# A change to a kernel

A Trainium2 kernel in raw Bass for eight cores. Each change is traced through the code before it is run; then its result is given, and at the end why.

## The inputs

From the reference program:

~~~python
D_MODEL = 1024
BATCH = 4
SEQ = 8192
DEPTH = 2
NORM_EPS = 1e-5
N_EVEN = (DEPTH + 1) // 2
N_ODD = DEPTH // 2
POOL_WINDOWS = (2, 4, 8, 16)
N_POOL_GROUPS = len(POOL_WINDOWS)
POOL_WIDTH = D_MODEL
POOL_GC = POOL_WIDTH // N_POOL_GROUPS
CONV_WIDTH = D_MODEL
CONV_K = 3
EVEN_WIDTH = POOL_WIDTH + CONV_WIDTH
EVEN_IN = POOL_WIDTH + 3 * CONV_WIDTH + EVEN_WIDTH
HEAD_DIM = 64
N_HEADS = D_MODEL // HEAD_DIM
N_KV_HEADS = 2
GROUP = N_HEADS // N_KV_HEADS
ATTN_WIDTH = N_HEADS * HEAD_DIM
KV_WIDTH = N_KV_HEADS * HEAD_DIM
ODD_IN = ATTN_WIDTH + 2 * KV_WIDTH + ATTN_WIDTH
WINDOW = 128
Q_BLOCK = 128
ROPE_THETA = 500000.0
ROT_DIMS = HEAD_DIM // 4
def setup_inputs(seed: int = 0) -> dict:
    key = jax.random.key(seed)
    ks = jax.random.split(key, 16)
    nrm = jax.random.normal
    f32 = jnp.float32
    x = nrm(ks[0], (BATCH, SEQ, D_MODEL), f32)
    positions = jnp.broadcast_to(jnp.arange(SEQ, dtype=jnp.int32), (BATCH, SEQ))
    norm_g = 1.0 + 0.02 * nrm(ks[1], (DEPTH, D_MODEL), f32)
    w_in_even = nrm(ks[2], (N_EVEN, D_MODEL, EVEN_IN), f32) * D_MODEL ** -0.5
    w_pool = nrm(ks[3], (N_EVEN, N_POOL_GROUPS, POOL_GC, POOL_GC), f32) * POOL_GC ** -0.5
    pool_scale = 1.0 + 0.02 * nrm(ks[4], (N_EVEN, POOL_WIDTH), f32)
    conv_w = nrm(ks[5], (N_EVEN, CONV_K, CONV_WIDTH), f32) * CONV_K ** -0.5
    w_out_even = nrm(ks[6], (N_EVEN, EVEN_WIDTH, D_MODEL), f32) * EVEN_WIDTH ** -0.5
    w_in_odd = nrm(ks[7], (N_ODD, D_MODEL, ODD_IN), f32) * D_MODEL ** -0.5
    b_in_odd = 0.02 * nrm(ks[8], (N_ODD, ODD_IN), f32)
    attn_sinks = nrm(ks[9], (N_ODD, N_HEADS), f32)
    w_out_odd = nrm(ks[10], (N_ODD, ATTN_WIDTH, D_MODEL), f32) * ATTN_WIDTH ** -0.5
    b_out_odd = 0.02 * nrm(ks[11], (N_ODD, D_MODEL), f32)
    final_norm_g = 1.0 + 0.02 * nrm(ks[12], (D_MODEL,), f32)
    return {"x": x, "positions": positions, "norm_g": norm_g,
            "w_in_even": w_in_even, "w_pool": w_pool, "pool_scale": pool_scale,
            "conv_w": conv_w, "w_out_even": w_out_even,
            "w_in_odd": w_in_odd, "b_in_odd": b_in_odd, "attn_sinks": attn_sinks,
            "w_out_odd": w_out_odd, "b_out_odd": b_out_odd,
            "final_norm_g": final_norm_g}
~~~

## The kernel

This version passes the check below. Parts that the changes do not touch are left out, as marked.

~~~python
from contextlib import ExitStack
import numpy as np
import concourse.bass as bass
import concourse.mybir as mybir
from concourse.bass_utils import run_bass_kernel_spmd
F32 = mybir.dt.float32
BF16 = mybir.dt.bfloat16
I32 = mybir.dt.int32
AF = mybir.ActivationFunctionType
ALU = mybir.AluOpType
AX = mybir.AxisListType
NCORES = 8
# ... lines 13 to 24 left out
TILE_BLOCKS = [list(range(4 * i, 4 * i + 4)) for i in range(7)] + [[28], [29, 30, 31, 32]]
# ... lines 26 to 29 left out
NT1 = 8
NB1 = 32
# ... lines 32 to 36 left out
C_BZ = 57
C_INVF = 65
C_NEG = 66
C_MHALF = 67
C_KV = 68
NCST = 70
R_BOUT = 0
R_FG = 1024
NROW = 2048
# ... lines 46 to 48 left out
W1_K, W1_V, W1_Q, W1_Z, W1_O = 0, 1, 2, 10, 18
class Signal:
# ... lines 51 to 58 left out
    def inc(self, key):
        self.n += self.step
        self.at[key] = self.n
        return self.sem, self.step
    def of(self, key):
# ... lines 64 to 78 stand in the diff
    + ["xk%d" % i for i in range(2)]
)
def layer0_steps():
    steps = []
    first = TILE_BLOCKS[0]
    for pair in (first[:2], first[2:], ["h"]):
        for what in ("n0s", "n0y", "n0T"):
            steps += [(what, 0, b) for b in pair]
    late = []
    for i, blocks in enumerate(TILE_BLOCKS):
# ... lines 89 to 97 left out
        rest = nxt[2:]
# ... lines 99 to 101 left out
        for st, b in enumerate(blocks):
# ... lines 103 to 107 left out
            if rest_T:
                steps.append(rest_T.pop(0))
            if st >= 2:
                steps.append(("n1T", i, blocks[st - 2]))
            if st >= 1:
                steps.append(("n1y", i, blocks[st - 1]))
        steps += rest_T
        late = [[("n1s", i, blocks[-1])] + ([("n1T", i, blocks[-2])] if len(blocks) > 1 else [])
                + [("n1y", i, blocks[-1])], [("n1T", i, blocks[-1])]]
        if not nxt:
            for part in late:
# ... lines 119 to 171 stand in the diff
            orders[eng].append((now + lag, no, (name, i, j)))
    return {eng: [step for _, _, step in sorted(steps)] for eng, steps in orders.items()}
def build():
    sig = {name: Signal() for name in COMPUTE}
    sig.update({name: Signal(16) for name in DMAS})
    bank_of = {}
    write_program(sig, bank_of)
    return write_program(sig, bank_of)
def custom_ap(ap, dims):
    return type(ap)(tensor=ap.tensor, offset=ap.offset, ap=dims)
def write_program(sig, bank_of):
    nc = bass.Bass("TRN2", target_bir_lowering=False)
    stack = ExitStack()
    for name, s in sig.items():
        s.bind(stack.enter_context(nc.semaphore("s_" + name)))
    mm = sig["mm"]
# ... lines 188 to 199 left out
    rowc_d = din("rowc", [128, NROW])
# ... lines 201 to 204 left out
    y1_d = nc.dram_tensor("y1d", [NB0, 128, 1024], BF16, kind="Internal").ap()
    q_d = nc.dram_tensor("qd", [2, 128, 8, 512], BF16, kind="Internal").ap()
    tab_d = nc.dram_tensor("tabd", [24, TL], F32, kind="Internal").ap()
    def sbuf(where, name, shape, dt):
        return where.enter_context(nc.sbuf_tensor(name, shape, dt))
# ... lines 210 to 216 stand in the diff
    frs = sbuf(stack, "frs", [128, 32], F32)
    a0 = ExitStack()
    we = sbuf(a0, "we", [128, 48, 1024], BF16)
# ... lines 220 to 226 left out
    SW = [sbuf(a0, "SW%d" % i, [128, 512], F32) for i in range(2)]
# ... lines 228 to 235 left out
    a1 = ExitStack()
    w1 = sbuf(a1, "w1", [128, 26, 1024], BF16)
    yL = sbuf(a1, "yL", [128, 2, 4, 8, 128], BF16)
    tq = sbuf(a1, "tq", [128, 2, 512], F32)
    tk = sbuf(a1, "tk", [32, 2, 512], F32)
    rt = sbuf(a1, "rt", [128, 4, 512], F32)
# ... lines 242 to 248 stand in the diff
    nm = sbuf(a1, "nm", [128, 2, 16], F32)
    dm = sbuf(a1, "dm", [128, 2, 16], F32)
    es = sbuf(a1, "es", [128, 2, 16], F32)
    mx = sbuf(a1, "mx", [128, 2, 4], F32)
    den = sbuf(a1, "den", [128, 4, 4], F32)
    P = sbuf(a1, "P", [128, 2, 2, 8, 128], BF16)
    PF = sbuf(a1, "PF", [128, 2, 8, 128], BF16)
    PU = sbuf(a1, "PU", [128, 2, 8, 128], BF16)
    PL = sbuf(a1, "PL", [128, 2, 8, 128], BF16)
# ... lines 258 to 269 stand in the diff
        return cst[:, i:i + 1]
    def we_chunk(kind, idx, part):
        if kind == "B":
            return we[:, 4 * idx + part, :]
        return we[:, 32 + 8 * part + idx, :]
# ... lines 275 to 280 left out
    order = [(s[0][1], s[2]) for s in l0 if s[0] in ("n0s", "n1s")]
    for no, who in enumerate(order):
# ... lines 283 to 290 left out
    def unit_free(i, k):
        no = unit_no(i, k) - 2
# ... lines 293 to 301 left out
    def layer0_done(e):
        for b in range(25, 33):
            e.wait_ge(*sig["hs%d" % (b % 8)].of(b))
        e.wait_ge(*sig["ys1"].of(31))
        e.wait_ge(*sig["ys0"].of(32))
        e.wait_ge(*sig["ybf"].of(("1", 32)))
        e.wait_ge(*sig["bmul"].of((LAST0, 7)))
        e.wait_ge(*sig["abig"].of(last_unit))
        e.wait_ge(*sig["wtail"].of(last_unit))
# ... lines 311 to 313 left out
    def _(e):
        e.dma_start(out=cst[:], in_=cst_d).then_inc(*sig["cstd"].inc(0))
        e.dma_start(out=SU[0][:, 0:264].bitcast(I32), in_=pos16).then_inc(*sig["posd"].inc(0))
        def load_x(b):
            if b != "h" and b >= 8:
                e.wait_ge(*sig["ybf"].of(("1", b - 8)))
                if b > 8:
                    e.wait_ge(*sig["hs%d" % (b % 8)].of(b - 8))
            if b == 7:
                e.wait_ge(*sig["ybf"].of(("0", "h")))
            e.dma_start(out=h[:, hslot[b], :], in_=x_ext[HIST + 128 * b:HIST + 128 * b + 128, :]).then_inc(
                *sig["x%d" % hslot[b]].inc(b))
        for b in TILE_BLOCKS[0]:
            load_x(b)
        e.dma_start(out=h[0:16, 7, :], in_=x_ext[0:16, :]).then_inc(*sig["xh"].inc(0))
# ... lines 329 to 334 stand in the diff
                e.wait_ge(*sig["resid"].of((0, b, 1)))
                e.dma_start(out=h1_d[128 * (b - 1):128 * b, :], in_=h[:, hslot[b], :]).then_inc(
                    *sig["hs%d" % hslot[b]].inc(b))
            if what == "n1T":
                e.wait_ge(*sig["y1d"].of(b))
                e.dma_start(out=y1_d[b], in_=y1s[:, b % 2, :]).then_inc(*sig["ys%d" % (b % 2)].inc(b))
            if (what, i, b) == ("unit",) + last_unit:
                e.wait_ge(*mm.of(("z",) + last_unit))
                e.dma_start(out=vec[:], in_=vec_d).then_inc(*sig["vecd"].inc(0))
# ... lines 344 to 346 left out
                for st in range(4):
                    e.wait_ge(*sig["ys%d" % ((1 + st) % 2)].of(1 + st))
                    e.dma_start(out=yL[:, 0, st, :, :].rearrange("p k t -> p (k t)"), in_=y1_d[1 + st]).then_inc(
# ... lines 350 to 382 left out
        for what, i, j in l1["SP"]:
# ... lines 384 to 426 left out
    def _(e):
# ... lines 428 to 447 left out
        def transposes(key, ends, src, banks):
            b = claim(banks, key, *ends)
            p = ps[:, b, :].bitcast(BF16)
            for kc in range(8):
                r = e.transpose(out=p[:, kc * 128:(kc + 1) * 128], in_=src[:, kc * 128:(kc + 1) * 128], identity=identb[:])
            r.then_inc(*mm.inc(key))
        e.wait_ge(*sig["ident"].of(0))
        for what, i, b in l0:
# ... lines 456 to 463 left out
            elif what in ("n0T", "n1T"):
                ly = what[1]
# ... lines 466 to 512 left out
            if what == "op":
                st = TILE_BLOCKS[i].index(b)
# ... lines 515 to 528 left out
        def proj1(key, w, src, n, ends):
            b = claim(proj_bank(), key, *ends)
            wk = w.rearrange("p (k n) -> p k n", k=8)
            for kc in range(8):
                r = e.matmul(out=ps[:, b, 0:n], lhsT=wk[:, kc, :], rhs=src(kc), start=kc == 0, stop=kc == 7)
            r.then_inc(*mm.inc(key))
        def y_tile(i):
            if i < 0:
                return lambda kc: yL[:, 1, 0, kc, :]
            return lambda kc: yL[:, i % 2, :, kc, :]
        arrived = set()
        for what, i, j in layer1_tensor_order():
            n = 128 if i < 0 else 512
            if what in "kqv" and i >= 0 and i not in arrived:
                arrived.add(i)
                for st in range(4):
                    e.wait_ge(*sig["yl%d" % (4 * (i % 2) + st)].of(4 * i + st))
            if what == "k":
                if i < 0:
                    e.wait_ge(*sig["wl2"].of("w1"))
                    e.wait_ge(*sig["yl4"].of(-1))
                proj1(("kl", i), w1[:, W1_K, :], y_tile(i), n, [("kcp", i)])
            if what == "q":
                if i == 0 and j in (0, 4):
                    e.wait_ge(*sig["wl%d" % (3 + j // 4)].of("w1"))
                proj1(("ql", i, j), w1[:, W1_Q + j, :], y_tile(i), n, [("rt", (i, j)) if j < 2 else ("qcp", (i, j))])
# ... lines 555 to 561 stand in the diff
                for st in range(1 if i < 0 else 4):
                    for kc in range(8):
                        lhs = yL[:, 1, 0, kc, :] if i < 0 else yL[:, i % 2, st, kc, :]
# ... lines 565 to 571 stand in the diff
                    e.wait_ge(*(sig["kcy"].of((t - 1, 0)) if t else sig["kad"].of(-1)))
                    e.wait_ge(*sig["kad"].of(t))
                pr = (4 * i + j) % 2
                b = claim([2 * pr, 2 * pr + 1], ("sc", i, j), ("pexp", (i, j)))
                for c2 in range(2):
# ... lines 577 to 587 stand in the diff
                    e.wait_ge(*sig["pu"].of((i, j // 2)))
                    e.wait_ge(*sig["pl"].of((i, j // 2)))
                if st == 0 and j == 0:
                    e.wait_ge(*sig["vd"].of(t))
                    e.wait_ge(*(sig["kcy"].of((t - 1, 1)) if t else sig["vd"].of(-1)))
                b = claim([5], ("pv", i, j), ("nrm", (i, j)))
                for c2 in range(2):
                    for kv in range(2):
                        hh = 4 * (j % 2) + 2 * c2 + kv
                        o = 128 * (2 * c2 + kv)
                        e.matmul(out=ps[:, b, o:o + 65], lhsT=PU[:, u, hh, :], rhs=vaug[:, t % 2, st, kv, :], start=True,
                                 stop=False)
# ... lines 600 to 605 stand in the diff
            if what == "op":
                if i == 0 and j == 0:
                    e.wait_ge(*sig["wl7"].of("w1"))
# ... lines 609 to 618 stand in the diff
        def act(out, in_, func, **kw):
            return e.activation(out=out, in_=in_, func=func, **kw)
        e.wait_ge(*sig["cstd"].of(0))
        e.wait_ge(*sig["ropd"].of("sin"))
        act(SU[0][:, 0:264], SW[0][:, 0:264], AF.Sin).then_inc(*sig["tsin"].inc("sin"))
        act(SU[1][:, 0:264], SW[0][:, 0:264], AF.Sin, scale=-1.0).then_inc(*sig["tsin"].inc("nsin"))
        e.wait_ge(*sig["ropd"].of("cos"))
        act(SW[1][:, 0:264], SZ[0][:, 0:264], AF.Sin).then_inc(*sig["tsin"].inc("cos"))
        e.wait_ge(*sig["tsin"].of("cos"))
# ... lines 628 to 630 left out
        for what, i, b in l0:
            if what in ("n0s", "n1s"):
                ly = what[1]
# ... lines 634 to 645 left out
            if what in ("n0y", "n1y"):
                ly = what[1]
# ... lines 648 to 651 left out
                act(ybuf[0:p, yslot[who], :], h[0:p, hslot[b], :], AF.Copy,
                    scale=rstd[0:p, int(ly), ncol(b):ncol(b) + 1]).then_inc(*sig["ybf"].inc(who))
            if what == "unit":
# ... lines 655 to 658 left out
                if i == 0:
# ... lines 660 to 669 left out
                    hb = bank_of[("hist",) + u]
# ... lines 671 to 677 left out
                if kind == "A":
# ... lines 679 to 682 left out
                    act(SZ[s][:, 0:n], ps[:, bank_of[("z",) + u], 0:n], AF.Silu).then_inc(*sig["silz"].inc(u))
                else:
                    e.wait_ge(*mm.of(("hc",) + u))
                    e.copy(out=SZ[s][:, 0:n], in_=ps[:, bank_of[("hc",) + u], 0:n]).then_inc(*sig["hcp"].inc(u))
                    e.wait_ge(*sig["cu"].of(u))
                    act(SZ[s][:, 0:n], SU[s][:, 2:2 + n], AF.Copy, scale=col(C_CW + 16 + idx)).then_inc(*sig["v0s"].inc(u))
                    e.wait_ge(*mm.of(("zb",) + u))
                    act(SW[s][:, 0:n], ps[:, bank_of[("zb",) + u], 0:n], AF.Silu).then_inc(*sig["silg"].inc(u))
        for what, i, j in l1["ACT"]:
            n = 128 if i < 0 else 512
            if what == "kc":
                e.wait_ge(*mm.of(("kl", i)))
                if i >= 0:
                    e.wait_ge(*sig["kad"].of(i - 1))
                act(Kc[:, 0:n], ps[:, bank_of[("kl", i)], 0:n], AF.Identity, bias=col(C_BK)).then_inc(*sig["kcp"].inc(i))
            if what == "qc":
                e.wait_ge(*mm.of(("ql", i, j)))
                if i >= 1:
# ... lines 701 to 717 stand in the diff
                    e.wait_ge(*mm.of(("pt", i - 2, j // 2)))
                b = bank_of[("sc", i, j)]
                for c2 in range(2):
                    for kv in range(2):
                        hh = 4 * (j % 2) + 2 * c2 + kv
                        r = act(P[:, i % 2, j // 2, hh, :], ps[:, b + c2, 128 * kv:128 * kv + 128], AF.Exp, scale=0.125,
                                bias=nm[:, i % 2, 4 * j + 2 * c2 + kv:4 * j + 2 * c2 + kv + 1])
                r.then_inc(*sig["pexp"].inc((i, j)))
                if j == 3:
                    e.wait_ge(*sig["dm"].of(i))
                    if i >= 2:
# ... lines 729 to 736 stand in the diff
            if what == "fs":
                e.wait_ge(*sig["resid"].of((1, i, 1)))
                if i >= 1:
# ... lines 740 to 749 stand in the diff
            return e.tensor_tensor(out=out, in0=a, in1=b, op=op)
        def stt(out, a, s, b, op0, op1):
# ... lines 752 to 759 stand in the diff
        def mark(ins, key=None):
            step[0] += 1
            k = key or step[0]
            ins.then_inc(*sig["ropd"].inc(k))
            e.wait_ge(*sig["ropd"].of(k))
        posi = SU[0][:, 0:264].bitcast(I32)
        ki = SU[1][:, 0:264].bitcast(I32)
        ang, tmp, cs = SZ[0][:, 0:264], SZ[1][:, 0:264], SW[0][:, 0:264]
# ... lines 768 to 780 left out
        for what, i, b in l0:
            if what in ("n0T", "n1T"):
                ly = what[1]
# ... lines 784 to 802 left out
            if what == "unit":
# ... lines 804 to 853 left out
                else:
                    e.wait_ge(*sig["hcp"].of(u))
                    e.wait_ge(*mm.of(("gc",) + u))
                    tt(SU[s][:, 2:2 + n], ps[:, bank_of[("gc",) + u], 0:n], SZ[s][:, 0:n], ALU.mult).then_inc(
                        *sig["cu"].inc(u))
                    e.wait_ge(*sig["cu"].of(u))
                    e.wait_ge(*sig["v0s"].of(u))
                    e.wait_ge(*sig["chead"].of(u))
                    stt(SZ[s][:, 0:n], SU[s][:, 1:1 + n], col(C_CW + 8 + idx), SZ[s][:, 0:n], ALU.mult, ALU.add).then_inc(
                        *sig["v1"].inc(u))
                    e.wait_ge(*sig["v1"].of(u))
                    stt(SZ[s][:, 0:n], SU[s][:, 0:n], col(C_CW + idx), SZ[s][:, 0:n], ALU.mult, ALU.add).then_inc(
                        *sig["v2"].inc(u))
                    e.wait_ge(*sig["silg"].of(u))
                    e.wait_ge(*mm.of(("gb",) + u))
                    tt(SW[s][:, 0:n], ps[:, bank_of[("gb",) + u], 0:n], SW[s][:, 0:n], ALU.mult).then_inc(*sig["gz"].inc(u))
            if what == "op":
                for nh in range(2):
                    e.wait_ge(*mm.of(("op", 0, b, nh)))
                    e.wait_ge(*sig["ybf"].of(("0", b)))
                    hv = h[:, hslot[b], 512 * nh:512 * nh + 512]
# ... lines 875 to 882 stand in the diff
        e.wait_ge(*sig["init1"].of("ns"))
        for what, i, j in l1["DVE"]:
            if what == "rt":
                ba = bank_of[("ql", i, j)]
# ... lines 887 to 892 left out
                stt(rt[:, 2 * j, :], ps[:, ba, :], col(C_BQ + j), tq[:, j, :], ALU.add, ALU.mult).then_inc(
                    *sig["rt"].inc((i, j, 0)))
                stt(rt[:, 2 * j + 1, :], ps[:, ba, :], col(C_BQ + j), tq[:, 1 - j, :], ALU.add, ALU.mult).then_inc(
                    *sig["rt"].inc((i, j)))
            if what == "kd":
                nb = 1 if i < 0 else 4
                e.wait_ge(*sig["kr"].of(i))
                if i >= 2:
                    e.wait_ge(*mm.of(("sc", 4 * (i - 2) + 3, 3)))
                    e.wait_ge(*sig["kcy"].of((i - 2, 0)))
                for kv in range(2):
                    dst = Kbd[:, 0, 0:1, kv, :] if i < 0 else Kbd[:, i % 2, 1:5, kv, :]
                    e.tensor_scalar(out=dst, in0=Kc[:, 0:128 * nb].rearrange("p (b t) -> p b t", b=nb),
                                    scalar1=col(C_KV + kv), scalar2=None, op0=ALU.mult).then_inc(
                        *sig["kad"].inc(i if kv else (i, "half")))
            if what == "vd":
# ... lines 909 to 912 left out
                else:
                    if i >= 2:
                        e.wait_ge(*mm.of(("pv", 4 * (i - 2) + 3, 3)))
                        e.wait_ge(*sig["kcy"].of((i - 2, 1)))
                    dst = vaug[:, i % 2, 1:5, :, 0:64]
# ... lines 918 to 982 stand in the diff
    def _(e):
        def load(no, key, dst, src):
            e.dma_start(out=dst, in_=src).then_inc(*sig["wl%d" % no].inc(key))
        def four(t, lo):
            return t[:, lo:lo + 4, :].rearrange("p c n -> p (c n)")
        def load0(no):
            if no < 8:
                load(no, 0, four(we, 4 * no), wB[no])
            elif no < 10:
                load(no, 0, four(we, 32 + 4 * (no - 8)), wut[no - 8])
            elif no == 10:
                load(no, 0, y1s[:, :, :].rearrange("p a b -> p (a b)"), wpl)
            elif no < 13:
                load(no, 0, four(we, 40 + 4 * (no - 11)), wzA[no - 11])
# ... lines 997 to 1016 stand in the diff
                ly = what[1]
                p = 16 if b == "h" else 128
                c = ncol(b)
                e.wait_ge(*sig["sq"].of((ly, b)))
                r = rstd[0:p, int(ly), c:c + 1]
                e.tensor_scalar(out=r, in0=ss[0:p, int(ly), c:c + 1], scalar1=EPS, scalar2=None, op0=ALU.add).then_inc(
                    *sig["rs0"].inc((ly, b)))
# ... lines 1024 to 1029 stand in the diff
                n = 128 * nblk(i)
                s = unit_no(i, b) % 2
                if i == 0:
                    while nload[0] < 17 and nload[0] < 4 + 2 * b:
                        load0(nload[0])
# ... lines 1035 to 1037 left out
                if i == 0 and b < 2:
                    for g in range(3):
                        e.wait_ge(*sig["tb%d" % g].of(0))
                if kind == "A":
                    e.wait_ge(*(sig["utail"].of((i - 1, b)) if i else sig["uhist"].of(u)))
                    e.tensor_copy(out=SU[s][:, 0:16], in_=ucar[:, idx, :]).then_inc(*sig["uhead"].inc(u))
                    e.wait_ge(*sig["uhead"].of(u))
                    e.wait_ge(*sig["ucp"].of(u))
# ... lines 1046 to 1069 left out
        for what, i, j in l1["POOL"]:
            if what == "kr":
# ... lines 1072 to 1079 left out
                e.tensor_tensor(out=XP[:, 0:n], in0=XP[:, 0:n], in1=tk[:, 1, 0:n], op=ALU.mult).then_inc(*sig["kb"].inc(i))
                e.wait_ge(*sig["kb"].of(i))
                e.tensor_tensor(out=kr, in0=kr, in1=XP[:, 0:n], op=ALU.add).then_inc(*sig["kr"].inc(i))
            if what == "kcy" and 0 <= i < NT1 - 1:
                e.wait_ge(*sig["kad"].of(i))
                e.wait_ge(*sig["vd"].of(i))
                if i >= 1:
                    e.wait_ge(*mm.of(("sc", 4 * (i - 1), 3)))
                    e.wait_ge(*mm.of(("pv", 4 * (i - 1), 3)))
# ... lines 1089 to 1091 left out
            if what == "qa":
                e.wait_ge(*sig["rt"].of((i, 1)))
                for p in range(2):
                    if i >= 1:
                        e.wait_ge(*sig["qd%d" % p].of(i - 1))
# ... lines 1097 to 1138 stand in the diff
    sub = w[:, cols]
    return np.ascontiguousarray(sub.reshape(8, 128, len(cols)).transpose(1, 0, 2).reshape(128, 8 * len(cols)))
def prepare(inputs):
# ... lines 1142 to 1170 left out
    cst = np.zeros((128, NCST), f)
# ... lines 1172 to 1183 left out
    rowc = np.zeros((128, NROW), f)
# ... lines 1185 to 1227 left out
~~~

## The check

Each version is built for the chip and then run in the instruction-level simulator with its race detector on. The run must end, and the outputs must be finite and agree with the reference within bounds. A version can fail by a data race, a semaphore race, a deadlock, NaN or inf, wrong values, a read of memory that it has not written, or a refusal by the build. The simulator fills memory that was never written with NaN and refuses most reads of bytes that still belong to an earlier tile.

## Change 1, to the kernel above

~~~diff
--- before.py
+++ after.py
@@ -64,15 +64,15 @@
         return self.sem, self.at.get(key, 1)
 COMPUTE = (
     "mm",
-    "sq", "ybf", "foldS", "uhist", "hhist", "ucp", "silz", "hcp", "v0s", "silg", "tsin", "kcp", "qcp", "zb", "th", "pexp",
-    "es", "pf", "fsq", "fsc",
-    "ident", "masku", "ropd", "foldV", "whist", "chist", "yTd", "y1d", "scan", "pcor", "pool", "abig", "cu", "v1", "v2",
-    "gz", "resid", "init1", "hbz", "neg", "cmb", "mx", "nm", "dm", "pu", "den", "rcp", "nrm", "gate", "rt", "vd", "kad",
+    "sq", "ybf", "foldS", "uhist", "hhist", "ucp", "silz", "hcp", "v0s", "silg", "tsin", "kcp", "qcp", "zs", "pexp",
+    "es", "pf", "fsq",
+    "ident", "ropd", "foldV", "whist", "chist", "yTd", "y1d", "scan", "pcor", "pool", "abig", "cu", "v1", "v2",
+    "gz", "resid", "init1", "neg", "cmb", "mx", "nm", "dm", "den", "rcp", "nrm", "gate", "rt", "vd", "kad",
     "idf", "mtri", "rs0", "rs", "uhead", "utail", "wtail", "chead", "ctail", "bmul", "ka", "kb", "kr", "kcy", "qad",
-    "pl", "bias", "zm", "zg", "fin",
+    "pu", "pl", "bout", "fsc", "fin",
 )
 DMAS = (
-    ["cstd", "pcd", "rowd", "vecd", "posd", "xh"] + ["tb%d" % i for i in range(3)] + ["x%d" % i for i in range(8)]
+    ["cstd", "pcd", "rowd", "vecd", "fgd", "posd", "xh"] + ["tb%d" % i for i in range(3)] + ["x%d" % i for i in range(8)]
     + ["wl%d" % i for i in range(15)] + ["hs%d" % i for i in range(8)] + ["ys%d" % i for i in range(2)]
     + ["yl%d" % i for i in range(8)] + ["tq%d" % i for i in range(2)] + ["tk%d" % i for i in range(2)]
     + ["qd%d" % i for i in range(8)] + ["qr%d" % i for i in range(2)]
@@ -119,53 +119,71 @@
                 steps += part
     return steps
 def layer1_tensor_order():
-    fill = [("z", 0, c) for c in range(4, 8)]
-    for i in range(1, NT1):
-        fill += [("k", i, 0), ("q", i, 0), ("q", i, 1), ("v", i, 0)]
-        fill += [("q", i, j) for j in range(2, 8)] + [("z", i, c) for c in range(8)]
     order = [("k", -1, 0), ("v", -1, 0)] + [("q", 0, j) for j in range(6)] + [("k", 0, 0), ("v", 0, 0)]
-    order += [("q", 0, j) for j in range(6, 8)] + [("z", 0, c) for c in range(4)]
-    for n in range(NB1 + 2):
-        a, b, c = (m if 0 <= m < NB1 else None for m in (n, n - 1, n - 2))
-        period = [("sc", a, 0), ("fa", c, 0), ("fill", 0, 0), ("pt", b, 0), ("fill", 0, 0), ("sc", a, 1), ("op", c, 0),
-                  ("pt", b, 1), ("fill", 0, 0), ("pv", b, 0), ("sc", a, 2), ("op", c, 1), ("pv", b, 1), ("fill", 0, 0),
-                  ("sc", a, 3), ("pv", b, 2)] + [("fill", 0, 0)] * (n % 4 < 2) + [("pv", b, 3)]
+    order += [("q", 0, j) for j in range(6, 8)] + [("z", 0, c) for c in range(8)]
+    for n in range(NB1 + 3):
+        t = n // 4 + 1
+        if t >= NT1:
+            fill = []
+        elif n % 2:
+            fill = [("z", t, 2 * (n % 4 - 1) + c) for c in range(4)]
+        else:
+            fill = [("v", t, 0)] if n % 4 else [("k", t, 0)]
+            fill += [("q", t, 2 * (n % 4) + j) for j in range(4)]
+        b, c, d = n - 1, n - 2, n - 3
+        if n % 2:
+            period = [("sv", n, 0), ("pt", b, 0), ("op", d, 1), ("sv", n, 1), ("fill", 0, 0), ("fa", c, 0), ("fill", 0, 0),
+                      ("pt", b, 1), ("fill", 0, 0), ("fill", 0, 0), ("sv", n, 2), ("op", c, 0), ("sv", n, 3)]
+        else:
+            period = [("sv", n, 0), ("pt", b, 0), ("op", d, 1), ("fill", 0, 0), ("sv", n, 1), ("fill", 0, 0), ("fa", c, 0),
+                      ("fill", 0, 0), ("sv", n, 2), ("pt", b, 1), ("fill", 0, 0), ("sv", n, 3), ("op", c, 0), ("fill", 0, 0)]
         for what, m, j in period:
             if what == "fill":
                 order += [fill.pop(0)] if fill else []
-            elif m is not None:
+            elif what == "sv" or 0 <= m < NB1:
                 order.append((what, m, j))
     return order
-STEP_US = {"sc": 0.45, "pt": 0.5, "pv": 0.25, "fa": 0.5, "op": 1.75, "k": 1.75, "q": 1.75, "z": 1.75, "v": 1.85}
+def values_of(n, j):
+    m, y = (n - 2, j + 2) if j < 2 else (n - 1, j - 2)
+    return (m, y) if 0 <= m < NB1 else None
+STEP_US = {"sv": 0.75, "pt": 0.5, "fa": 0.5, "op": 1.95, "k": 1.75, "q": 1.75, "z": 1.75, "v": 1.85}
 AFTER = {
     "k": [("ACT", "kc", 0.1), ("SP", "kx", 0.8), ("POOL", "kr", 3.0), ("DVE", "kd", 8.0)],
     "q": [("DVE", "rt", 0.1), ("ACT", "qc", 0.1), ("POOL", "qa", 1.7), ("SP", "qd", 1.5)],
     "v": [("DVE", "vd", 0.1)],
-    "z": [("ACT", "zt", 0.1), ("POOL", "zm", 1.6)],
-    "sc": [("DVE", "cm", 0.1), ("ACT", "ex", 2.0), ("POOL", "hb", 0.1)],
-    "pt": [("DVE", "pu", 0.1), ("ACT", "pf", 1.0), ("POOL", "pl", 2.2)],
-    "pv": [("DVE", "nr", 0.1)],
+    "z": [("ACT", "zs", 0.1)],
+    "sv": [("DVE", "sv", 0.1), ("ACT", "ex", 2.9)],
+    "pt": [("ACT", "pf", 0.1), ("POOL", "pl", 1.3)],
     "fa": [("DVE", "ga", 0.1)],
-    "op": [("DVE", "rs", 0.1), ("ACT", "fs", 1.0), ("POOL", "fr", 2.4), ("ACT", "fn", 6.0), ("POOL", "ff", 7.2),
-           ("SP", "st", 10.0), ("SP", "hl", 14.0)],
+    "op": [("DVE", "rs", 0.1), ("ACT", "fs", 1.0), ("POOL", "ff", 2.6), ("SP", "st", 6.8), ("SP", "hl", 10.0)],
 }
 def layer1_orders():
     orders = {"ACT": [], "DVE": [], "POOL": [], "SP": []}
     now = 0.0
+    late = {}
     for no, (what, i, j) in enumerate(layer1_tensor_order()):
-        if what == "sc" and j == 0:
+        if what == "sv":
+            two = (i, j - 2) if j >= 2 else (i - 1, j + 2)
+            if two in late and late[two][0] > now:
+                orders["ACT"].append((now, -1, ("ex",) + two))
+            elif two in late:
+                orders["ACT"].append(late[two] + (("ex",) + two,))
+        if what == "sv" and j == 0 and i < NB1:
             if i % 4 == 0:
                 orders["SP"].append((now, no, ("tab", i // 4 + 1, 0)))
             if i % 4 == 1:
                 orders["POOL"].append((now, no, ("kcy", i // 4, 0)))
                 orders["SP"].append((now, no, ("yl", i // 4 + 2, 0)))
             if i == 0:
+                orders["POOL"].append((now, no, ("bo", 0, 0)))
                 orders["SP"].append((now, no, ("hl", -1, 0)))
         now += STEP_US[what]
         for eng, name, lag in AFTER[what]:
-            if name in ("hb",) and j:
+            if j == 0 and name in ("fs", "ff", "st", "hl"):
                 continue
-            if j == 0 and name in ("fs", "fr", "fn", "ff", "st", "hl"):
+            if name == "ex":
+                if i < NB1:
+                    late[(i, j)] = (now + lag, no)
                 continue
             if name == "rt" and j >= 2 or name == "qc" and j < 2 or name == "qa" and j != 1 or name == "qd" and j == 0:
                 continue
@@ -210,7 +228,6 @@
     cst = sbuf(stack, "cstt", [128, NCST], F32)
     identb = sbuf(stack, "identb", [128, 128], BF16)
     msk = sbuf(stack, "msk", [128, 128], F32)
-    masku = sbuf(stack, "masku", [128, 128], BF16)
     ss = sbuf(stack, "ss", [128, 2, NB0 + 1], F32)
     rstd = sbuf(stack, "rstd", [128, 2, NB0 + 1], F32)
     fss = sbuf(stack, "fss", [128, 32], F32)
@@ -242,7 +259,6 @@
     qs = sbuf(a1, "qs", [128, 8, 512], BF16)
     Kc = sbuf(a1, "Kc", [128, 512], F32)
     vec = sbuf(a1, "vect", [128, NVEC], F32)
-    hbz = sbuf(a1, "hbz", [128, 8], F32)
     Kbd = sbuf(a1, "Kbd", [128, 2, 5, 2, 128], BF16)
     XP = sbuf(a1, "XP", [32, 512], F32)
     vaug = sbuf(a1, "vaug", [128, 2, 5, 2, 65], BF16)
@@ -258,12 +274,14 @@
     qT = sbuf(a1, "qT", [128, 2, 8, 512], BF16)
     attn = sbuf(a1, "attn", [128, 2, 1024], BF16)
     junk = sbuf(a1, "junk", [128, 1024], BF16)
-    zb = sbuf(a1, "zb", [128, 2, 512], F32)
-    th = sbuf(a1, "th", [128, 2, 512], F32)
-    zg = sbuf(a1, "zg", [128, 2, 8, 512], BF16)
+    zg = sbuf(a1, "zg", [128, 3, 8, 512], BF16)
+    bo = sbuf(a1, "bo", [128, 1024], BF16)
+    ones = sbuf(a1, "ones", [128, 128], BF16)
     ag = sbuf(a1, "ag", [128, 3, 8, 128], BF16)
     h1 = sbuf(a1, "h1", [128, 5, 1024], F32)
-    rowc = sbuf(a1, "rowct", [128, NROW], F32)
+    fgr = sbuf(a1, "fgr", [128, 1024], F32)
+    brest = zg[:, 2, 0:4, :].rearrange("p c t -> p (c t)").bitcast(F32)
+    bpart = zg[:, 2, 4:6, :].rearrange("p c t -> p (c t)")
     a1.close()
     ps = stack.enter_context(nc.psum_tensor("ps", [128, 8, 512], F32))
     def col(i):
@@ -329,6 +347,8 @@
         e.dma_start(out=pcorr[:], in_=pcorr_d).then_inc(*sig["pcd"].inc(0))
         for what, i, b in l0:
             if what == "unit" and b == 3 and i + 1 < NT0:
+                if i == 0:
+                    e.wait_ge(*mm.of(("gb", 0, 3)))
                 for nb in TILE_BLOCKS[i + 1]:
                     load_x(nb)
             if what == "n1y" and b >= 1:
@@ -555,7 +575,7 @@
             if what == "z":
                 if i == 0 and j in (0, 4):
                     e.wait_ge(*sig["wl%d" % (5 + j // 4)].of("w1"))
-                proj1(("zl", i, j), w1[:, W1_Z + j, :], y_tile(i), n, [("th", (i, j))])
+                proj1(("zl", i, j), w1[:, W1_Z + j, :], y_tile(i), n, [("zs", (i, j))])
             if what == "v":
                 b = claim(proj_bank(), ("vl", i), ("vd", i))
                 wv = w1[:, W1_V, :].rearrange("p (k n) -> p k n", k=8)
@@ -565,7 +585,7 @@
                         r = e.matmul(out=ps[:, b, 128 * st:128 * st + 128], lhsT=lhs, rhs=wv[:, kc, :], start=kc == 0,
                                      stop=kc == 7)
                 r.then_inc(*mm.inc(("vl", i)))
-            if what == "sc":
+            if what == "sv" and i < NB1:
                 t, st = divmod(i, 4)
                 if st == 0 and j == 0:
                     e.wait_ge(*sig["qr%d" % (t % 2)].of(t))
@@ -577,11 +597,8 @@
                     r = e.matmul(out=ps[:, b + c2, :], lhsT=qT[:, t % 2, 2 * j + c2, 128 * st:128 * st + 128],
                                  rhs=Kbd[:, t % 2, st:st + 2, :, :].rearrange("p a b t -> p (a b t)"), start=True, stop=True)
                 r.then_inc(*mm.inc(("sc", i, j)))
-            if what == "pt":
-                e.wait_ge(*sig["pexp"].of((i, 2 * j + 1)))
-                transposes(("pt", i, j), [("pu", (i, j)), ("pf", (i, j))],
-                           P[:, i % 2, j, :, :].rearrange("p h t -> p (h t)"), [4])
-            if what == "pv":
+            if what == "sv" and values_of(i, j):
+                i, j = values_of(i, j)
                 t, st = divmod(i, 4)
                 u = j // 2
                 if j % 2 == 0:
@@ -600,6 +617,10 @@
                         r = e.matmul(out=ps[:, b, o:o + 65], lhsT=PL[:, u, hh, :], rhs=vaug[:, t % 2, st + 1, kv, :],
                                      start=False, stop=True)
                 r.then_inc(*mm.inc(("pv", i, j)))
+            if what == "pt":
+                e.wait_ge(*sig["pexp"].of((i, 2 * j + 1)))
+                transposes(("pt", i, j), [("pf", (i, j))],
+                           P[:, i % 2, j, :, :].rearrange("p h t -> p (h t)"), [4])
             if what == "fa":
                 e.wait_ge(*sig["nrm"].of((i, 3)))
                 transposes(("aT", i), [("gate", i)], attn[:, i % 2, :], [5])
@@ -609,10 +630,14 @@
                     e.wait_ge(*sig["wl8"].of("w1"))
                 if j == 0:
                     e.wait_ge(*sig["gate"].of(i))
+                    if i == 0:
+                        for part in range(3):
+                            e.wait_ge(*sig["bout"].of(("row", part)))
                 b = claim(proj_bank(), ("op", 1, i, j), ("resid", (1, i, j)))
+                e.matmul(out=ps[:, b, :], lhsT=ones[0:65, :], rhs=bo[0:65, 512 * j:512 * j + 512], start=True, stop=False)
                 for kc in range(8):
                     r = e.matmul(out=ps[:, b, :], lhsT=ag[:, i % 3, kc, :], rhs=w1[:, W1_O + kc, 512 * j:512 * j + 512],
-                                 start=kc == 0, stop=kc == 7)
+                                 start=False, stop=kc == 7)
                 r.then_inc(*mm.inc(("op", 1, i, j)))
     @block.scalar
     def _(e):
@@ -701,17 +726,16 @@
                     e.wait_ge(*sig["qd%d" % j].of(i - 1))
                 act(qs[:, j, :], ps[:, bank_of[("ql", i, j)], :], AF.Identity, bias=col(C_BQ + j)).then_inc(
                     *sig["qcp"].inc((i, j)))
-            if what == "zt":
-                s = (8 * i + j) % 2
+            if what == "zs":
                 if i == 0 and j == 0:
                     layer0_done(e)
-                    e.wait_ge(*sig["hbz"].of(0))
-                if i or j >= 2:
-                    e.wait_ge(*sig["zg"].of((i, j - 2) if j >= 2 else (i - 1, j + 6)))
+                if i == 2 and j == 0:
+                    e.wait_ge(*sig["bout"].of(("row", 2)))
+                if i >= 3 and j == 0:
+                    e.wait_ge(*sig["gate"].of(4 * (i - 3) + 3))
                 e.wait_ge(*mm.of(("zl", i, j)))
-                z = ps[:, bank_of[("zl", i, j)], :]
-                act(zb[:, s, :], z, AF.Identity, scale=0.5, bias=hbz[:, j:j + 1]).then_inc(*sig["zb"].inc((i, j)))
-                act(th[:, s, :], z, AF.Tanh, scale=0.5, bias=hbz[:, j:j + 1]).then_inc(*sig["th"].inc((i, j)))
+                act(zg[:, i % 3, j, :], ps[:, bank_of[("zl", i, j)], :], AF.Silu, bias=col(C_BZ + j)).then_inc(
+                    *sig["zs"].inc((i, j)))
             if what == "ex":
                 e.wait_ge(*sig["nm"].of((i, j)))
                 if i >= 2 and j % 2 == 0:
@@ -729,8 +753,9 @@
                         e.wait_ge(*sig["den"].of((i - 2, 3)))
                     act(es[:, i % 2, :], dm[:, i % 2, :], AF.Exp).then_inc(*sig["es"].inc(i))
             if what == "pf":
-                e.wait_ge(*sig["pu"].of((i, j)))
+                e.wait_ge(*mm.of(("pt", i, j)))
                 if i >= 1:
+                    e.wait_ge(*sig["pu"].of((i - 1, j)))
                     e.wait_ge(*sig["pl"].of((i - 1, j)))
                 e.copy(out=PF[:, j, :, :].rearrange("p h t -> p (h t)"),
                        in_=ps[:, bank_of[("pt", i, j)], :].bitcast(BF16)).then_inc(*sig["pf"].inc((i, j)))
@@ -740,10 +765,6 @@
                     e.wait_ge(*sig["fsq"].of(i - 1))
                 act(junk[:], h1[:, i % 5, :], AF.Square, scale=1.0 / 32, accum_out=fss[:, i:i + 1]).then_inc(
                     *sig["fsq"].inc(i))
-            if what == "fn":
-                e.wait_ge(*sig["rs"].of(("f", i)))
-                hv = h1[:, i % 5, :]
-                act(hv, hv, AF.Copy, scale=frs[:, i:i + 1]).then_inc(*sig["fsc"].inc(i))
     @block.vector
     def _(e):
         def tt(out, a, b, op):
@@ -752,8 +773,7 @@
             return e.scalar_tensor_tensor(out=out, in0=a, scalar=s, in1=b, op0=op0, op1=op1)
         e.wait_ge(*sig["idf"].of(1))
         e.tensor_copy(out=identb[:], in_=SW[1][:, 0:128]).then_inc(*sig["ident"].inc(0))
-        e.wait_ge(*sig["mtri"].of(0))
-        e.tensor_copy(out=masku[:], in_=SW[1][:, 128:256]).then_inc(*sig["masku"].inc(0))
+        e.wait_ge(*sig["mtri"].of("msk"))
         e.wait_ge(*sig["cstd"].of(0))
         e.wait_ge(*sig["posd"].of(0))
         step = [0]
@@ -875,8 +895,6 @@
                     tt(hv, ps[:, bank_of[("op", 0, b, nh)], :], hv, ALU.add).then_inc(*sig["resid"].inc((0, b, nh)))
         e.wait_ge(*mm.of(("op", 0, 32, 1)))
         e.memset(vaug[:, :, :, :, 64:65], 1.0).then_inc(*sig["init1"].inc("vo"))
-        e.tensor_scalar(out=hbz[:], in0=cst[:, C_BZ:C_BZ + 8], scalar1=0.5, scalar2=None, op0=ALU.mult).then_inc(
-            *sig["hbz"].inc(0))
         nsink = vec[:, V_NSINK:V_NSINK + 16]
         e.wait_ge(*sig["vecd"].of(0))
         e.tensor_scalar(out=nsink, in0=nsink, scalar1=-1.0, scalar2=None, op0=ALU.mult).then_inc(*sig["init1"].inc("ns"))
@@ -918,65 +936,65 @@
                 tt(dst, ps[:, bank_of[("vl", i)], 0:128 * nb].rearrange("p (b k d) -> p b k d", b=nb, k=2),
                    vec[:, V_BV:V_BV + 128].rearrange("p (k d) -> p k d", k=2).unsqueeze(1).to_broadcast([128, nb, 2, 64]),
                    ALU.add).then_inc(*sig["vd"].inc(i))
-            if what == "cm":
-                b = bank_of[("sc", i, j)]
-                pair = ps[:, b:b + 2, :].rearrange("p c (a k t) -> p c a k t", a=2, k=2)
-                old, new = pair[:, :, 0, :, :], pair[:, :, 1, :, :]
-                e.wait_ge(*mm.of(("sc", i, j)))
-                if i == 0:
-                    e.tensor_scalar(out=old, in0=old, scalar1=col(C_NEG), scalar2=None, op0=ALU.add).then_inc(
-                        *sig["neg"].inc(j))
-                    e.wait_ge(*sig["neg"].of(j))
-                e.copy_predicated(out=old, mask=msk[:].bitcast(I32).unsqueeze(1).unsqueeze(1).to_broadcast([128, 2, 2, 128]),
-                                  data=new).then_inc(*sig["cmb"].inc((i, j)))
-                e.wait_ge(*sig["cmb"].of((i, j)))
-                e.tensor_reduce(out=mx[:, j % 2, :], in_=old, axis=AX.X, op=ALU.max).then_inc(*sig["mx"].inc((i, j)))
-                e.wait_ge(*sig["mx"].of((i, j)))
-                if i >= 2 and j == 0:
-                    e.wait_ge(*sig["es"].of(i - 2))
-                stt(nm[:, i % 2, 4 * j:4 * j + 4], mx[:, j % 2, :], -0.125, nsink[:, 4 * j:4 * j + 4],
-                    ALU.mult, ALU.min).then_inc(*sig["nm"].inc((i, j)))
-                if j == 3:
+            if what == "sv":
+                val = values_of(i, j)
+                if i < NB1:
+                    b = bank_of[("sc", i, j)]
+                    pair = ps[:, b:b + 2, :].rearrange("p c (a k t) -> p c a k t", a=2, k=2)
+                    old, new = pair[:, :, 0, :, :], pair[:, :, 1, :, :]
+                    e.wait_ge(*mm.of(("sc", i, j)))
+                    if i == 0:
+                        e.tensor_scalar(out=old, in0=old, scalar1=col(C_NEG), scalar2=None, op0=ALU.add).then_inc(
+                            *sig["neg"].inc(j))
+                        e.wait_ge(*sig["neg"].of(j))
+                    e.copy_predicated(out=old, mask=msk[:].bitcast(I32).unsqueeze(1).unsqueeze(1).to_broadcast(
+                        [128, 2, 2, 128]), data=new).then_inc(*sig["cmb"].inc((i, j)))
+                if val:
+                    m, y = val
+                    pv = ps[:, bank_of[("pv",) + val], :].rearrange("p (h d) -> p h d", h=4)
+                    sm = den[:, y, :]
+                    if y == 0:
+                        e.wait_ge(*sig["es"].of(m))
+                    e.wait_ge(*mm.of(("pv",) + val))
+                    if m:
+                        e.wait_ge(*sig["nrm"].of((m - 1, y)))
+                    tt(sm.unsqueeze(2), pv[:, :, 64:65], es[:, m % 2, 4 * y:4 * y + 4].unsqueeze(2), ALU.add).then_inc(
+                        *sig["den"].inc(val))
+                if i < NB1:
+                    e.wait_ge(*sig["cmb"].of((i, j)))
+                    e.tensor_reduce(out=mx[:, j % 2, :], in_=old, axis=AX.X, op=ALU.max).then_inc(*sig["mx"].inc((i, j)))
+                if val:
+                    e.wait_ge(*sig["den"].of(val))
+                    e.reciprocal(out=sm, in_=sm).then_inc(*sig["rcp"].inc(val))
+                if i < NB1:
+                    e.wait_ge(*sig["mx"].of((i, j)))
+                    if i >= 2 and j == 0:
+                        e.wait_ge(*sig["es"].of(i - 2))
+                    stt(nm[:, i % 2, 4 * j:4 * j + 4], mx[:, j % 2, :], -0.125, nsink[:, 4 * j:4 * j + 4],
+                        ALU.mult, ALU.min).then_inc(*sig["nm"].inc((i, j)))
+                if val:
+                    e.wait_ge(*sig["rcp"].of(val))
+                    if val == (0, 0):
+                        layer0_done(e)
+                    if m >= 2 and y == 0:
+                        e.wait_ge(*mm.of(("aT", m - 2)))
+                    tt(attn[:, m % 2, 256 * y:256 * y + 256].rearrange("p (h d) -> p h d", h=4), pv[:, :, 0:64],
+                       sm.unsqueeze(2).to_broadcast([128, 4, 64]), ALU.mult).then_inc(*sig["nrm"].inc(val))
+                if i < NB1 and j == 3:
                     e.wait_ge(*sig["nm"].of((i, 3)))
                     tt(dm[:, i % 2, :], nm[:, i % 2, :], nsink, ALU.subtract).then_inc(*sig["dm"].inc(i))
-            if what == "pu":
-                e.wait_ge(*mm.of(("pt", i, j)))
-                if i >= 1:
-                    e.wait_ge(*mm.of(("pv", i - 1, 2 * j + 1)))
-                tt(PU[:, j, :, :], ps[:, bank_of[("pt", i, j)], :].bitcast(BF16).rearrange("p (h t) -> p h t", h=8),
-                   masku[:].unsqueeze(1).to_broadcast([128, 8, 128]), ALU.mult).then_inc(*sig["pu"].inc((i, j)))
-            if what == "nr":
-                pv = ps[:, bank_of[("pv", i, j)], :].rearrange("p (h d) -> p h d", h=4)
-                k = (i, j)
-                if j == 0:
-                    e.wait_ge(*sig["es"].of(i))
-                e.wait_ge(*mm.of(("pv",) + k))
-                sm = den[:, j, :]
-                if i:
-                    e.wait_ge(*sig["nrm"].of((i - 1, j)))
-                tt(sm.unsqueeze(2), pv[:, :, 64:65], es[:, i % 2, 4 * j:4 * j + 4].unsqueeze(2), ALU.add).then_inc(
-                    *sig["den"].inc(k))
-                e.wait_ge(*sig["den"].of(k))
-                e.reciprocal(out=sm, in_=sm).then_inc(*sig["rcp"].inc(k))
-                e.wait_ge(*sig["rcp"].of(k))
-                if i == 0 and j == 0:
-                    e.wait_ge(*sig["zb"].of((0, 0)))
-                if i >= 2 and j == 0:
-                    e.wait_ge(*mm.of(("aT", i - 2)))
-                tt(attn[:, i % 2, 256 * j:256 * j + 256].rearrange("p (h d) -> p h d", h=4), pv[:, :, 0:64],
-                   sm.unsqueeze(2).to_broadcast([128, 4, 64]), ALU.mult).then_inc(*sig["nrm"].inc(k))
             if what == "ga":
                 t, st = divmod(i, 4)
                 e.wait_ge(*mm.of(("aT", i)))
-                e.wait_ge(*sig["zg"].of((t, 7)))
+                e.wait_ge(*sig["zs"].of((t, 7)))
                 if i >= 3:
                     e.wait_ge(*mm.of(("op", 1, i - 3, 1)))
                 tt(ag[:, i % 3, :, :], ps[:, bank_of[("aT", i)], :].bitcast(BF16).rearrange("p (k t) -> p k t", k=8),
-                   zg[:, t % 2, :, 128 * st:128 * st + 128], ALU.mult).then_inc(*sig["gate"].inc(i))
+                   zg[:, t % 3, :, 128 * st:128 * st + 128], ALU.mult).then_inc(*sig["gate"].inc(i))
             if what == "rs":
                 e.wait_ge(*mm.of(("op", 1, i, j)))
                 if j == 0:
-                    e.wait_ge(*sig["bias"].of(i))
+                    e.wait_ge(*sig["x%d" % (i % 5)].of(("1", i)))
                 hv = h1[:, i % 5, 512 * j:512 * j + 512]
                 tt(hv, ps[:, bank_of[("op", 1, i, j)], :], hv, ALU.add).then_inc(*sig["resid"].inc((1, i, j)))
     @block.gpsimd
@@ -997,20 +1015,18 @@
             elif no < 17:
                 q = (2, 3, 0, 1)[no - 13]
                 load((13, 14, 0, 1)[q], "wo%d" % q, four(wo, 4 * q), woe[q])
-        load0(0)
-        load0(1)
         e.wait_ge(*sig["cstd"].of(0))
         e.memset(SW[1][:, 0:128], 0.0).then_inc(*sig["idf"].inc(0))
         e.wait_ge(*sig["idf"].of(0))
         e.affine_select(out=SW[1][:, 0:128], in_=SW[1][:, 0:128], pattern=[[-1, 128]], compare_op=ALU.not_equal, fill=1.0,
                         base=0, channel_multiplier=1).then_inc(*sig["idf"].inc(1))
         e.memset(msk[:], 1.0).then_inc(*sig["mtri"].inc("one"))
-        e.memset(SW[1][:, 128:256], 1.0).then_inc(*sig["mtri"].inc("ones"))
-        e.wait_ge(*sig["mtri"].of("ones"))
+        e.wait_ge(*sig["mtri"].of("one"))
         e.affine_select(out=msk[:], in_=msk[:], pattern=[[-1, 128]], compare_op=ALU.is_ge, fill=0.0, base=0,
                         channel_multiplier=1).then_inc(*sig["mtri"].inc("msk"))
-        e.affine_select(out=SW[1][:, 128:256], in_=SW[1][:, 128:256], pattern=[[-1, 128]], compare_op=ALU.is_gt, fill=0.0,
-                        base=0, channel_multiplier=1).then_inc(*sig["mtri"].inc(0))
+        e.wait_ge(*sig["x0"].of(0))
+        e.wait_ge(*sig["x1"].of(1))
+        load0(0)
         nload = [2]
         for what, i, b in l0:
             if what in ("n0s", "n1s"):
@@ -1024,6 +1040,8 @@
                 e.wait_ge(*sig["rs0"].of((ly, b)))
                 e.tensor_tensor(out=r, in0=r, in1=cst[0:p, C_MHALF:C_MHALF + 1], op=ALU.pow).then_inc(
                     *sig["rs"].inc((ly, b)))
+                if ly == "0" and b == 3:
+                    load0(1)
             if what == "unit":
                 kind, idx = UNITS[b]
                 u = (i, b)
@@ -1097,42 +1115,46 @@
                     a, c = ((0, 2), (3, 1))[p]
                     e.tensor_tensor(out=qs[:, p, :], in0=rt[:, a, :], in1=rt[:, c, :],
                                     op=(ALU.subtract, ALU.add)[p]).then_inc(*sig["qad"].inc((i, p)))
-            if what == "zm":
-                s = (8 * i + j) % 2
-                if i == 0 and j == 0:
-                    layer0_done(e)
-                    e.dma_start(out=rowc[:], in_=rowc_d).then_inc(*sig["rowd"].inc(0))
-                if i >= 2 and j == 0:
-                    e.wait_ge(*sig["gate"].of(4 * (i - 2) + 3))
-                e.wait_ge(*sig["zb"].of((i, j)))
-                e.wait_ge(*sig["th"].of((i, j)))
-                e.tensor_tensor(out=th[:, s, :], in0=th[:, s, :], in1=zb[:, s, :], op=ALU.mult).then_inc(
-                    *sig["zm"].inc((i, j)))
-                e.wait_ge(*sig["zm"].of((i, j)))
-                e.tensor_tensor(out=zg[:, i % 2, j, :], in0=th[:, s, :], in1=zb[:, s, :], op=ALU.add).then_inc(
-                    *sig["zg"].inc((i, j)))
-            if what == "hb":
-                e.wait_ge(*sig["x%d" % (i % 5)].of(("1", i)))
-                e.wait_ge(*sig["rowd"].of(0))
-                e.tensor_tensor(out=h1[:, i % 5, :], in0=h1[:, i % 5, :], in1=rowc[:, R_BOUT:R_BOUT + 1024],
-                                op=ALU.add).then_inc(*sig["bias"].inc(i))
+            if what == "bo":
+                layer0_done(e)
+                e.dma_start(out=brest, in_=rowc_d[:, R_BOUT:R_BOUT + 1024]).then_inc(*sig["rowd"].inc("b"))
+                e.dma_start(out=fgr[:], in_=rowc_d[:, R_FG:R_FG + 1024]).then_inc(*sig["fgd"].inc(0))
+                e.memset(bo[:], 0.0).then_inc(*sig["bout"].inc("zero"))
+                e.memset(ones[:], 1.0).then_inc(*sig["bout"].inc("ones"))
+                e.wait_ge(*sig["bout"].of("ones"))
+                e.wait_ge(*sig["rowd"].of("b"))
+                for part in range(3):
+                    if part:
+                        e.tensor_tensor(out=brest, in0=brest, in1=bpart, op=ALU.subtract).then_inc(
+                            *sig["bout"].inc(("rest", part)))
+                        e.wait_ge(*sig["bout"].of(("rest", part)))
+                    e.tensor_copy(out=bpart, in_=brest).then_inc(*sig["bout"].inc(("part", part)))
+                    e.wait_ge(*sig["bout"].of(("part", part)))
+                    r = 32 * part
+                    e.tensor_copy(out=bo[r:r + 1, :], in_=bpart[r:r + 1, :]).then_inc(*sig["bout"].inc(("row", part)))
+                    e.wait_ge(*sig["bout"].of(("row", part)))
             if what == "pl":
                 e.wait_ge(*sig["pf"].of((i, j)))
                 if i >= 1:
                     e.wait_ge(*mm.of(("pv", i - 1, 2 * j + 1)))
+                e.affine_select(out=PU[:, j, :, :], in_=PF[:, j, :, :], pattern=[[0, 8], [-1, 128]], compare_op=ALU.is_gt,
+                                fill=0.0, base=0, channel_multiplier=1).then_inc(*sig["pu"].inc((i, j)))
                 e.affine_select(out=PL[:, j, :, :], in_=PF[:, j, :, :], pattern=[[0, 8], [1, 128]], compare_op=ALU.is_ge,
                                 fill=0.0, base=0, channel_multiplier=-1).then_inc(*sig["pl"].inc((i, j)))
-            if what == "fr":
+            if what == "ff":
                 e.wait_ge(*sig["fsq"].of(i))
                 e.tensor_scalar(out=frs[:, i:i + 1], in0=fss[:, i:i + 1], scalar1=EPS, scalar2=None, op0=ALU.add).then_inc(
                     *sig["rs0"].inc(("f", i)))
                 e.wait_ge(*sig["rs0"].of(("f", i)))
                 e.tensor_tensor(out=frs[:, i:i + 1], in0=frs[:, i:i + 1], in1=col(C_MHALF), op=ALU.pow).then_inc(
                     *sig["rs"].inc(("f", i)))
-            if what == "ff":
+                e.wait_ge(*sig["rs"].of(("f", i)))
+                hv = h1[:, i % 5, :]
+                e.tensor_scalar(out=hv, in0=hv, scalar1=frs[:, i:i + 1], scalar2=None, op0=ALU.mult).then_inc(
+                    *sig["fsc"].inc(i))
                 e.wait_ge(*sig["fsc"].of(i))
-                e.tensor_tensor(out=h1[:, i % 5, :], in0=h1[:, i % 5, :], in1=rowc[:, R_FG:R_FG + 1024], op=ALU.mult).then_inc(
-                    *sig["fin"].inc(i))
+                e.wait_ge(*sig["fgd"].of(0))
+                e.tensor_tensor(out=hv, in0=hv, in1=fgr[:], op=ALU.mult).then_inc(*sig["fin"].inc(i))
     stack.close()
     return nc
 def _blk(w, cols):
~~~

### Trace

**Step 1, hunks in order.**
- Signal lists: `zb, th, masku, hbz, bias, zm, zg` go; `zs, bout, fgd` come; `pu, fsc` change owner.
- Tensor order: `sc`/`pv` merge into `sv`, periods run to NB1+3, and `values_of` delays values. `AFTER` and `ex` placement are rewritten.
- SBUF: `masku, hbz, zb, th, rowc` go; `zg` gets 3 slots; `bo, ones, fgr` and the views `brest, bpart` come.
- SP: one wait on `("gb", 0, 3)`.
- PE: `sv`, `pt` ending on `pf`, and a bias matmul in `op`.
- ACT: `zs` by Silu, `pf` waits, `fn` removed.
- DVE: merged `sv`; `pu`, `masku` and `hbz` removed; `rs` waits for the h1 load.
- Pool: startup, `bo`, `pl` with PU, merged `ff`.

**Step 2, signals and space.** Does a printed line still use a removed name? `mm.of(("zb",) + u)` is a key of `mm`, not the removed signal. The `sig["zb"]` waits and the `hbz` and `bias` waits leave, and so does the `masku` increment. Each of `pu`, `fsc`, `bout` is incremented by Pool alone and `zs` by ACT alone, so no counter gains a second engine. `rowd` and `fgd` get one DMA each. Per partition: -256 -32 -8192 +8192 +2048 +256 -4096 = -2080 bytes, so space shrinks.

**Step 3, order.** n=0: `sv(0,0..3)` gives scores only, except that `values_of` yields (-2,·) or (-1,·), both None. n=1: `sv(1,2)` carries value (0,0). n=2: `sv(2,0)` and `sv(2,1)` carry (0,2) and (0,3), then `fa(0)`. n=32: values (30,2),(30,3),(31,0),(31,1). n=33: (31,2),(31,3), then `fa(31)` and `op(31,0)`. n=34: `op(31,1)`. Every block is finished. Fills: an even period has five slots for five items (k+q0–3, or v+q4–7); an odd one has four for z0–3 or z4–7. Nothing is dropped. `"sv" in "kqv"` is false, so the yL wait is not misfired.

**Step 4, exponent placement and a cycle.** `ex(n,j)` is queued no later than the start of the second `sv` after it, with number -1. Is it ahead of its consumers? `sv(n,j+2)` reclaims the score banks at `pexp(n,j)`; `pt(n-1,1)` needs `pexp(n-1,3)`, placed by `sv(n,1)`, which precedes that `pt` in both period forms. At n=32, `sv(32,0)` and `sv(32,1)` release `ex(31,2)` and `ex(31,3)`. `ex(i,3)` needs `dm(i)`, from DVE's `sv(i,3)`, whose pv comes from the same PE step. That pv needs PU/PL of `pt(i-1,0)`, several steps earlier. `es(i)` then meets `sv(i+1,2)`. No cycle.

**Step 5, bank 5.** The sequence is pv(m,2), pv(m,3), aT(m), pv(m+1,0). Claims wait on `nrm`, `nrm`, `gate`. DVE gets `sv(n,1)`, `ga(n-2)`, `sv(n,2)` in that order, so `gate` is ahead of the next value wait. Bank 4 has one reader now: ACT's copy. Its end is `pf`, matching the claim.

**Step 6, DVE interleave.** Within `sv`, `cmb`, `den`, `mx`, `rcp`, `nm`, `nrm` each wait on their producer: `sig["cmb"].of((i, j))`, `sig["den"].of(val)`, `sig["mx"].of((i, j))`, `sig["rcp"].of(val)`. Same-engine read-after-write needs these, since the Trainium skill's VectorE page says the drain is no visibility fence; all are present. `den` reuse waits on `nrm` of (m-1,y), `es` reuse on `den(i-2,3)`, `attn` reuse on `aT(m-2)`. Names `old` and `pv` are guarded by the same conditions that define them.

**Step 7, PU, PL and PF.** Pool waits on `pf(i,j)` and on `pv(i-1,2j+1)` before overwriting both. For j=1, pv(i-1,3) is in `sv(i+1,1)`, before `pt(i,1)`. ACT overwrites PF only after `pu` and `pl` of (i-1,j). PU keeps p-t>0, which is the old `masku` condition; PL is unchanged. Sources are SBUF, so Pool reads no PSUM.

**Step 8, moved values and vaug.** `vd(i)` waits on pv(4i-5,3), which now sits at n=4i-3, j=1. Would a v issued earlier than that block DVE and hence PE? `fill = [("v", t, 0)] if n % 4` with n even puts v(i) at n=4i-2, after it. pv(4i,0) comes at n=4i+1. `kcy(t)` at n=4t+1 waits on pv(4(t-1),3), issued at n=4t-2. Both directions hold.

**Step 9, zg.** Three slots: zs(i,0) for i≥3 waits on `gate(4(i-3)+3)`, the last reader. That gate is at n=4i-7, while z(i,0) is at n=4i-3. Slot 2 is also `brest`/`bpart`; zs(2,0) waits on `("row", 2)`, after Pool's last read of it. Silu(z+b) equals the old tanh form.

**Step 10, `bo`.** `brest`: 4×512 bf16 = 1024 fp32; `bpart`: 1024 bf16. `bout` values: zero 1, ones 2, part/row 3,4, rest 5, then 6,7,8,9, row2 10. Each Pool read follows a wait, the rowd DMA included. Rows land at partitions 0, 32 and 64; the others are zeros, so `ones[0:65]` sums three bf16 parts of the bias. Rows 32 and 64 need bias in those partitions; the old full-tile add of `rowc` used it there. Only the ones matmul has start=True, and all nine cover the same bank region, as the PSUM accumulation rule asks. The first `op` waits for all three rows.

**Step 11, region reuse.** a1 lies over layer 0's buffers. Pool runs `layer0_done` in `bo`, before that step's DMAs and memsets; ACT before zs(0,0), hence before P, es and PF; DVE before the first `attn`. The den write follows `es(0)`, itself behind ACT's wait. h1 moves by 2272 bytes; its load guards on SP are left out.

**Step 12, tail.** `rs` waits directly on `x%d` of ("1",i), replacing the bias step. `ff` waits on fsq, rs0, rs, fsc and fgd; `fin` still ends it, which is the name for the store. ag: gate(i+3) waits on `op(i,1)`, at n=i+3, while `fa(i+3)` is at n=i+5.

**Step 13, startup.** Pool waits on x0 and x1 and then issues load 0; load 1 follows n0s of block 3, which precedes every unit; `nload` starts at 2. msk: one=1, msk=2, and DVE waits for 2. Could SP's wait on `gb(0,3)` deadlock? It needs unit 3's weights, which Pool issues by then, and no tile-1 block before unit 3; the lines that place tile-1 norm steps, UNITS and hslot are left out.

**Step 14, forecast.** No printed line gives a fault. The riskiest new access is `brest` inside zg slot 2, closed by `if i == 2 and j == 0` waiting on `("row", 2)`. Residual doubt lies in SP's new wait and in the shifted h1 against unseen guards. The version is expected to pass.

Verdict before the run: it passes the check (chance of passing: 82 in 100).

### Result

The version passed the check.

## Why change 1 passed

A near version deadlocked:

~~~text
DeadlockException: Deadlock detected!
simulate(): machine quiescent with 5 timeline(s) still parked — deadlock:
  Core 0: ACT waits for PE, PE waits for ACT.
  Core 0: ACT is stuck at I-13646 (EventSemaphore, just before kernel.py:751): s_mm (Sem100) is 638 and must be >= 641. PE I-7406 (Matmult, kernel.py:588) would add 1, but comes 3 instructions after I-7403, where PE is stuck; 520 more instructions would add to it.
  Core 0: PE is stuck at I-7403 (EventSemaphore, just before kernel.py:588): s_pexp (Sem115) is 6 and must be >= 7. ACT I-13654 (Activation, kernel.py:636) would add 1, but comes 8 instructions after I-13646, where ACT is stuck; 121 more instructions would add to it.
[cut]
~~~

From that version to this one:

~~~diff
--- before.py
+++ after.py
@@ -129,6 +129,6 @@
             fill = [("z", t, 2 * (n % 4 - 1) + c) for c in range(4)]
         else:
-            fill = [("q", t, j) for j in range(3, 8)] if n % 4 else [("k", t, 0), ("q", t, 0), ("q", t, 1), ("v", t, 0),
-                                                                  ("q", t, 2)]
+            fill = [("v", t, 0)] if n % 4 else [("k", t, 0)]
+            fill += [("q", t, 2 * (n % 4) + j) for j in range(4)]
         b, c, d = n - 1, n - 2, n - 3
         if n % 2:
@@ -161,5 +161,12 @@
     orders = {"ACT": [], "DVE": [], "POOL": [], "SP": []}
     now = 0.0
+    late = {}
     for no, (what, i, j) in enumerate(layer1_tensor_order()):
+        if what == "sv":
+            two = (i, j - 2) if j >= 2 else (i - 1, j + 2)
+            if two in late and late[two][0] > now:
+                orders["ACT"].append((now, -1, ("ex",) + two))
+            elif two in late:
+                orders["ACT"].append(late[two] + (("ex",) + two,))
         if what == "sv" and j == 0 and i < NB1:
             if i % 4 == 0:
@@ -175,5 +182,7 @@
             if j == 0 and name in ("fs", "ff", "st", "hl"):
                 continue
-            if name == "ex" and i >= NB1:
+            if name == "ex":
+                if i < NB1:
+                    late[(i, j)] = (now + lag, no)
                 continue
             if name == "rt" and j >= 2 or name == "qc" and j < 2 or name == "qa" and j != 1 or name == "qd" and j == 0:
~~~

The fragile place is ACT's static order. `sv(2,0)` reclaims the score banks of (1,2): `pr = (4 * i + j) % 2` is 0 for both. So PE needs `pexp` 7, the seventh exponent, (1,2). PE reaches `pt(1,0)` only after that step, while `pf(1,0)` on ACT waits for that transpose. ACT must therefore run `ex(1,2)` before `pf(1,0)`.

In the near version the order came from lags alone. From the end of `sv(1,2)`, `ex` sorts at 2.9. `sv(1,3)`, `sv(2,0)` and `pt(1,0)` take 0.75 + 0.75 + 0.5 with no `op` or fill between, so `pf` sorts at 2.1, first. The message matches: PE waits for `s_pexp` 7; ACT waits for `s_mm` 641 at 638, and the three missing increments are sc(2,0), pv(0,2), pt(1,0). The message names no steps; this mapping comes from the code.

This version closes it with `orders["ACT"].append((now, -1, ("ex",) + two))`. If the lag lies beyond the start of the claiming `sv`, `ex` takes that start time, ahead of anything PE issues later. The deciding rule is the code's semaphore order on an in-order engine; the Trainium skill's PSUM page calls the ScalarE queue strict FIFO. The moved `v` and `q` fills play no part in this cycle.

On a chip. No chip run of this version is shown, and a pass in the simulator leaves that open.

The trace in hindsight. The forecast was right. Step 4 decided it: `ex(n,j)` is queued "no later than the start of the second `sv` after it", ahead of the step that reclaims its banks. It named the bank claim and `pt(n-1,1)`, but not `pf(n-1,0)`, the ACT step that overtook in the near run; its bound covers that step too. Recounted: the fills of five and four, the value blocks in steps 3 and 8, and the `bout` count of 10 all hold. Step 4's "with number -1" is too broad: it holds only where the lag lies beyond that start, and otherwise `ex` keeps its own time and number through `late[two]`, which leaves the bound true. Steps 11 and 13 rested partly on left-out lines and said so. The pass settles, for the simulator only, the doubts left open in step 14.

To carry over. When per-engine queues are sorted by estimated times, check that each step which frees a bank is queued ahead of any step on its engine that waits for work issued after that bank's next claim, especially in the first periods, where skipped steps shorten the gaps.
